# A change to a kernel

A Trainium2 kernel in Tile for eight cores. Each change is traced through the code before it is run; then its result is given, and at the end why.

## The inputs

From the reference program:

~~~python
D_MODEL = 1024
BATCH = 1
SEQ = 256
DEPTH = 2
EPS = 1e-6
D_FF = 4 * D_MODEL
CONV_CH = D_MODEL // 2
CONV_WIDTH = 31
ATTN_HEAD_DIM = 64
ATTN_HEADS = (D_MODEL // 2) // ATTN_HEAD_DIM
ATTN_WIDTH = ATTN_HEADS * ATTN_HEAD_DIM
MOBA_BLOCK = 256
MOBA_TOP_K = 3
MOBA_Q_CHUNK = 32
AB_IN_WIDTH = 2 * CONV_CH + 3 * ATTN_WIDTH
AB_OUT_WIDTH = CONV_CH + ATTN_WIDTH
LRU_WIDTH = D_MODEL
LRU_HEADS = 8
LRU_BLOCK = LRU_WIDTH // LRU_HEADS
LRU_CONV_WIDTH = 4
LRU_C = 8.0
N_EVEN = (DEPTH + 1) // 2
N_ODD = DEPTH // 2
kernel_name = "hybrid_conformer_moba_rglru_block"
_drawn_inputs = setup_float32
def setup_float32(seed: int = 0) -> dict:
    key = jax.random.key(0)
    ks = iter(jax.random.split(key, 32))
    f32 = jnp.float32
    def nrm(shape, fan_in):
        return jax.random.normal(next(ks), shape, f32) * (fan_in ** -0.5)
    def gain(shape):
        return 1.0 + 0.02 * jax.random.normal(next(ks), shape, f32)
    def bias(shape):
        return 0.01 * jax.random.normal(next(ks), shape, f32)
    x = jax.random.normal(next(ks), (BATCH, SEQ, D_MODEL), f32)
    a_c = jax.random.uniform(next(ks), (N_ODD, LRU_WIDTH), f32, 0.9, 0.999)
    a_base = a_c ** (1.0 / LRU_C)
    lam = jnp.log(a_base) - jnp.log1p(-a_base)
    return {
        "x": x,
        "mix_norm": gain((DEPTH, D_MODEL)),
        "mlp_norm": gain((DEPTH, D_MODEL)),
        "w_up": nrm((DEPTH, D_MODEL, D_FF), D_MODEL),
        "w_down": nrm((DEPTH, D_FF, D_MODEL), D_FF),
        "ab_w_in": nrm((N_EVEN, D_MODEL, AB_IN_WIDTH), D_MODEL),
        "ab_conv_w": nrm((N_EVEN, CONV_WIDTH, CONV_CH), CONV_WIDTH),
        "ab_ln_g": gain((N_EVEN, CONV_CH)),
        "ab_ln_b": bias((N_EVEN, CONV_CH)),
        "ab_w_out": nrm((N_EVEN, AB_OUT_WIDTH, D_MODEL), AB_OUT_WIDTH),
        "c_w_in": nrm((N_ODD, D_MODEL, 2 * LRU_WIDTH), D_MODEL),
        "c_conv_w": nrm((N_ODD, LRU_CONV_WIDTH, LRU_WIDTH), LRU_CONV_WIDTH),
        "c_conv_b": bias((N_ODD, LRU_WIDTH)),
        "c_w_r": nrm((N_ODD, LRU_HEADS, LRU_BLOCK, LRU_BLOCK), LRU_BLOCK),
        "c_b_r": bias((N_ODD, LRU_HEADS, LRU_BLOCK)),
        "c_w_i": nrm((N_ODD, LRU_HEADS, LRU_BLOCK, LRU_BLOCK), LRU_BLOCK),
        "c_b_i": bias((N_ODD, LRU_HEADS, LRU_BLOCK)),
        "c_lambda": lam,
        "c_w_out": nrm((N_ODD, LRU_WIDTH, D_MODEL), LRU_WIDTH),
        "final_norm": gain((D_MODEL,)),
    }
def setup_float32(seed=0):
    import zlib
    import numpy as np
    out = dict(_drawn_inputs(seed))
    spreads = {}
    factors = {'mix_norm': 2.85,
     'ab_ln_g': 14.1,
     'ab_ln_b': 27.884,
     'c_conv_b': 23.405,
     'c_b_r': 64.0,
     'c_b_i': 81.824,
     'final_norm': 23.476,
     'mlp_norm': 5.207}
    for name, (base, spread) in spreads.items():
        noise = np.random.default_rng([zlib.crc32(name.encode()), seed]).standard_normal(out[name].shape)
        drawn = base * np.exp(spread * noise) if base else spread * noise
        out[name] = __import__('jax').numpy.asarray(drawn.astype(out[name].dtype))
    for name, factor in factors.items():
        out[name] = (out[name] * factor).astype(out[name].dtype)
    return out
def setup_inputs():
    return {k: jnp.asarray(v).astype(jnp.bfloat16) for k, v in setup_float32(0).items()}
~~~

## The kernel

This version passes the check below.

~~~python
from concourse import mybir
import concourse.bass as bass
from concourse.masks import make_identity
AF = mybir.ActivationFunctionType
OP = mybir.AluOpType
AX = mybir.AxisListType
BF = mybir.dt.bfloat16
F32 = mybir.dt.float32
MESH = ("core_a", "core_b", "hbm")
GROUPS = [list(range(8))]
EPS = 1e-6
LOG_SET = "natural_log_exp_and_others"
def input_shard_spec():
    return {
        "w_up": (None, None, MESH),
        "w_down": (None, MESH, None),
        "ab_conv_w": (None, None, MESH),
        "ab_w_out": (None, None, "hbm"),
        "c_w_out": (None, None, "hbm"),
        "c_conv_w": (None, None, MESH),
        "c_conv_b": (None, MESH),
        "c_w_r": (None, MESH, None, None),
        "c_b_r": (None, MESH, None),
        "c_w_i": (None, MESH, None, None),
        "c_b_i": (None, MESH, None),
        "c_lambda": (None, MESH),
    }
def kernel(tc, ins, outs):
    with tc.sbuf_pool(name="sb", bufs=1) as sb, tc.psum_pool(name="ps", bufs=1) as psp:
        with tc.manual_schedule():
            body(tc, ins, outs, sb, psp)
def body(tc, ins, outs, sb, psp):
    nc = tc.nc
    V, S, P, T = nc.vector, nc.scalar, nc.gpsimd, nc.tensor
    out = outs[0]
    def st(shape, dt, name):
        return sb.tile(shape, dt, name=name)
    def bank(shape, dt, b, name):
        return psp.tile(shape, dt, name=name, tag="bank%d" % b)
    xs = st([128, 2, 1024], BF, "xs")
    nc.sync.dma_start(out=xs[:, 0, :], in_=ins["x"][0, 0:128, :])
    nc.scalar.dma_start(out=xs[:, 1, :], in_=ins["x"][0, 128:256, :])
    S.preload_act_table_set("exp_and_others")
    prA = st([16, 128], BF, "prA")
    nc.scalar.dma_start(out=prA[:], in_=ins["mix_norm"][:, :].rearrange("a (k p) -> (a k) p", p=128))
    prB = st([16, 128], BF, "prB")
    V.memset(prB[:], 0.0)
    prM = st([16, 128], BF, "prM")
    nc.scalar.dma_start(out=prB[0:15, :], in_=ins["ab_conv_w"][0, 0:30, :].rearrange("(j two) c -> j (two c)", two=2))
    nc.scalar.dma_start(out=prB[15:16, 0:64], in_=ins["ab_conv_w"][0, 30:31, :])
    pid = nc.sync.partition_id()
    half = pid % 2
    pidv = nc.vector.partition_id()
    halfv = pidv % 2
    win = st([128, 8, 5, 64], BF, "win")
    wsrc = ins["ab_w_in"][0].rearrange("(k p) (g c) -> p k g c", p=128, g=5)
    for g in (1, 0, 2, 3, 4):
        nc.sync.dma_start(out=win[:, :, g, :], in_=wsrc[:, :, g, bass.ds(pid * 64, 64)])
    nc.sync.dma_start(out=prM[:], in_=ins["mlp_norm"][:, :].rearrange("a (k p) -> (a k) p", p=128))
    lnp = st([128, 2, 4], BF, "lnp")
    nc.sync.dma_start(out=lnp[:, 0, :], in_=ins["ab_ln_g"][0].rearrange("(p b) -> p b", b=4))
    nc.sync.dma_start(out=lnp[:, 1, :], in_=ins["ab_ln_b"][0].rearrange("(p b) -> p b", b=4))
    xo = st([64, 512], BF, "xo")
    nc.sync.dma_start(out=xo[:], in_=ins["x"][0, bass.ds((pid // 2) * 64, 64), bass.ds(half * 512, 512)])
    wo0 = st([128, 8, 512], BF, "wo0")
    for h in (1, 0):
        for q in range(2):
            nc.sync.dma_start(
                out=wo0[:, 4 * h + 2 * q : 4 * h + 2 * q + 2, :],
                in_=ins["ab_w_out"][0, 512 * h : 512 * h + 512, :].rearrange("(p b) c -> p b c", b=4)[:, 2 * q : 2 * q + 2, :],
            )
    prC = st([8, 128], BF, "prC")
    nc.sync.dma_start(out=prC[0:4, :], in_=ins["c_conv_w"][0])
    for r, nm in ((4, "c_conv_b"), (7, "c_lambda")):
        nc.sync.dma_start(out=prC[r : r + 1, :], in_=ins[nm][:, :])
    for r, nm in ((5, "c_b_r"), (6, "c_b_i")):
        nc.sync.dma_start(out=prC[r : r + 1, :], in_=ins[nm][:, 0, :])
    wup = [st([128, 8, 512], BF, "wup%d" % i) for i in range(2)]
    wdn = [st([128, 4, 1024], BF, "wdn%d" % i) for i in range(2)]
    cwi = st([128, 8, 2, 128], BF, "cwi")
    wri = st([128, 2, 128], BF, "wri")
    wo1 = st([128, 8, 512], BF, "wo1")
    gf = st([128, 256], BF, "gf")
    gate_n = [0]
    def gate(t):
        P.memset(t, 0.0)
    def load_up(i, k0):
        nc.sync.dma_start(out=wup[i][:, k0 : k0 + 2, :], in_=ins["w_up"][i, 128 * k0 : 128 * k0 + 256, :].rearrange("(k p) c -> p k c", p=128))
    def load_dn(i, f):
        nc.sync.dma_start(out=wdn[i][:, f, :], in_=ins["w_down"][i, 128 * f : 128 * f + 128, :])
    def load_cwi():
        csrc = ins["c_w_in"][0].rearrange("(k p) (g c) -> p k g c", p=128, g=2)
        for g in (1, 0):
            for q in range(2):
                nc.sync.dma_start(out=cwi[:, 4 * q : 4 * q + 4, g, :], in_=csrc[:, 4 * q : 4 * q + 4, g, bass.ds(pid * 128, 128)])
        nc.sync.dma_start(out=wri[:, 0, :], in_=ins["c_w_r"][0, 0])
        nc.sync.dma_start(out=wri[:, 1, :], in_=ins["c_w_i"][0, 0])
    def load_wo1():
        for q in range(4):
            nc.sync.dma_start(out=wo1[:, 2 * q : 2 * q + 2, :], in_=ins["c_w_out"][0, 256 * q : 256 * q + 256, :].rearrange("(r p) c -> p r c", p=128))
    def load_gf():
        for q in range(4):
            nc.sync.dma_start(
                out=gf[32 * q : 32 * q + 32, :],
                in_=ins["final_norm"][256 * q : 256 * q + 256].partition_broadcast(32),
            )
    zc = st([64, 4, 2, 64], BF, "zc")
    ya = st([64, 4, 2, 64], BF, "ya")
    zcr = st([128, 4, 64], BF, "zcr")
    yar = st([128, 4, 64], BF, "yar")
    xg = [st([128, 4, 64], BF, "xg%d" % i) for i in range(2)]
    hx = [[st([128, 8, 64], BF, "hx%d_%d" % (i, p)) for p in range(4)] for i in range(2)]
    dn = [[st([128, 8, 2, 32], BF, "dn%d_%d" % (i, p)) for p in range(4)] for i in range(2)]
    dr = [[st([128, 8, 2, 32], BF, "dr%d_%d" % (i, p)) for p in range(4)] for i in range(2)]
    x2b = st([128, 8, 32], BF, "x2b")
    cx = st([128, 4, 8, 2, 32], BF, "cx")
    r2 = st([128, 32], F32, "r2")
    rb2 = st([128, 8, 32], F32, "rb2")
    yc = st([128, 4, 2, 64], BF, "yc")
    ycr = st([128, 8, 64], BF, "ycr")
    fo = st([128, 256], BF, "fo")
    fr = [st([32, 8, 256], BF, "fr%d" % q) for q in range(4)]
    shared = [zcr, yar, *hx[0], *hx[1], *dr[0], *dr[1], rb2, ycr, *fr, cx]
    with tc.collective(replica_groups=GROUPS, shared_outs=[t[:] for t in shared], sems=len(shared) + 3) as cc:
        sem_of = {id(t): s for t, s in zip(shared, cc.sems)}
        cx_sems = cc.sems[len(shared) - 1 :]
        def send(dst, src, pat, kind="rearrange", **kw):
            send_to(dst[:], sem_of[id(dst)], src, pat, kind, **kw)
        def send_to(dst, s, src, pat, kind="rearrange", **kw):
            inc = cc.remote_dma_broadcast_einops(dst, src, remote_sem=s, **{kind: pat}, **kw)
            cc.wait_inc(s, inc, acquire=[dst])
        idb = st([128, 128], BF, "idb")
        make_identity(nc, idb[:])
        onesb = st([128, 128], BF, "onesb")
        V.memset(onesb[:], 1.0)
        wrm = st([128, 512], BF, "wrm")
        V.memset(wrm[:], 0.0)
        nwarm = [0]
        def warm(n, cols=256):
            nwarm[0] += 1
            pwm = bank([128, 512], F32, 7, "pwm%d" % nwarm[0])
            for _ in range(n):
                T.matmul(pwm[:, 0:cols], onesb[:], wrm[:, 0:cols], start=True, stop=True)
        epst = st([128, 1], F32, "epst")
        V.memset(epst[:], EPS)
        nhalf = st([128, 2], F32, "nhalf")
        V.memset(nhalf[:], -0.5)
        quart = st([128, 1], F32, "quart")
        V.memset(quart[:], 0.25)
        stab = st([128, 8], F32, "stab")
        for h in range(8):
            V.memset(stab[:, h : h + 1], 2.0 ** -(h + 1))
        slope = st([128, 1], F32, "slope")
        V.tensor_copy(slope[:], stab[:, bass.ds(pidv, 1)])
        idf = st([128, 128], F32, "idf")
        V.tensor_copy(idf[:], idb[:])
        id2 = st([128, 64], F32, "id2")
        V.tensor_scalar(id2[0:64, :], idf[0:64, 0:64], 0.5, None, op0=OP.mult)
        V.tensor_scalar(id2[64:128, :], idf[64:128, 64:128], 0.5, None, op0=OP.mult)
        dist = st([128, 384], F32, "dist")
        P.iota(dist[:, 0:128], [[1, 128]], base=0, channel_multiplier=-1, allow_small_or_imprecise_dtypes=True)
        P.iota(dist[:, 128:384], [[1, 256]], base=-128, channel_multiplier=-1, allow_small_or_imprecise_dtypes=True)
        bias0 = st([128, 384], BF, "bias0")
        V.tensor_scalar(bias0[:], dist[:], slope[:], None, op0=OP.mult)
        bias = st([128, 384], BF, "bias")
        P.affine_select(bias[:, 0:128], bias0[:, 0:128], [[-1, 128]], OP.is_ge, -1e30, base=0, channel_multiplier=1)
        P.affine_select(bias[:, 128:384], bias0[:, 128:384], [[-1, 256]], OP.is_ge, -1e30, base=128, channel_multiplier=1)
        onesf = st([128, 128], F32, "onesf")
        P.memset(onesf[:], 1.0)
        onel = st([128, 128], BF, "onel")
        P.memset(onel[:], 1.0 / 512)
        z2 = st([128, 288], BF, "z2")
        P.memset(z2[:], 0.0)
        xp = st([128, 260], BF, "xp")
        P.memset(xp[:], 0.0)
        ssq = st([128, 3], F32, "ssq")
        junk0 = st([128, 1024], BF, "junk0")
        junk1 = st([128, 1024], BF, "junk1")
        S.activation(junk0[:], xs[:, 0, :], AF.Square, scale=1.0 / 32, accum_out=ssq[:, 0:1])
        S.activation(junk0[:, 0:512], xs[:, 1, 0:512], AF.Square, scale=1.0 / 32, accum_out=ssq[:, 1:2])
        V.scalar_tensor_tensor(
            junk1[:, 0:512], xs[:, 1, 512:1024], 1.0 / 1024, xs[:, 1, 512:1024], op0=OP.mult, op1=OP.mult, accum_out=ssq[:, 2:3]
        )
        rx = st([128, 2], F32, "rx")
        sse = st([128, 2], F32, "sse")
        P.tensor_tensor(sse[:, 0:1], ssq[:, 0:1], epst[:], op=OP.add)
        P.tensor_tensor(rx[:, 0:1], sse[:, 0:1], nhalf[:, 0:1], op=OP.pow)
        V.scalar_tensor_tensor(sse[:, 1:2], ssq[:, 1:2], EPS, ssq[:, 2:3], op0=OP.add, op1=OP.add)
        P.tensor_tensor(rx[:, 1:2], sse[:, 1:2], nhalf[:, 0:1], op=OP.pow)
        pxb = [bank([128, 3, 256], BF, b, "px%d" % b) for b in (0, 1, 5)]
        def px(k):
            return pxb[k // 3][:, k % 3, :]
        warm(5)
        prAT = st([128, 16], F32, "prAT")
        ppa = bank([128, 16], BF, 2, "ppa")
        prBT = st([128, 16], F32, "prBT")
        ppb = bank([128, 16], BF, 4, "ppb")
        for i in range(2):
            for k in range(8):
                T.transpose(px(k)[:, 128 * i : 128 * i + 128], xs[:, i, 128 * k : 128 * k + 128], idb[:])
            if i == 0:
                T.transpose(ppa[:], prA[:], idb[0:16, 0:16])
        T.transpose(ppb[:], prB[:], idb[0:16, 0:16])
        V.tensor_copy(prAT[:], ppa[:])
        V.tensor_copy(prBT[:], ppb[:])
        warm(4)
        def gmix(a, k):
            return prAT[:, 8 * a + k : 8 * a + k + 1]
        xt = st([128, 8, 256], BF, "xt")
        dg = st([128, 2, 128], F32, "dg")
        dve_k = (0, 1, 2, 6, 7)
        for k in range(8):
            if k in dve_k:
                V.tensor_scalar(xt[:, k, :], px(k), gmix(0, k), None, op0=OP.mult)
            else:
                S.activation(xt[:, k, :], px(k), AF.Copy, scale=gmix(0, k))
            if k in (1, 2):
                V.tensor_scalar(dg[:, k - 1, :], idf[:], rx[:, k - 1 : k], None, op0=OP.mult)
        dd = st([128, 16, 64], BF, "dd")
        P.tensor_tensor(
            dd[:],
            id2[:].unsqueeze(1).broadcast_to([128, 16, 64]),
            prBT[:].unsqueeze(2).broadcast_to([128, 16, 64]),
            op=OP.mult,
        )
        def gmlp(a, k):
            return prMT[:, 8 * a + k : 8 * a + k + 1]
        prMT = st([128, 16], F32, "prMT")
        def scale_w(w, k, g, eng):
            if eng is S:
                S.activation(w, w, AF.Copy, scale=g)
            else:
                eng.tensor_scalar(w, w, g, None, op0=OP.mult)
        def scale_up(i, k, eng):
            scale_w(wup[i][:, k, :], k, gmlp(i, k), eng)
        korder = (0, 3, 1, 4, 2, 5, 6, 7)
        pvg = bank([128, 256], F32, 3, "pvg")
        for n, k in enumerate(korder):
            T.matmul(pvg[:], win[:, k, 0:2, :], xt[:, k, :], start=(n == 0), stop=(n == 7))
        prb = bank([128, 256], F32, 6, "prb")
        for i in range(2):
            T.matmul(prb[:, 128 * i : 128 * i + 128], onesf[:], dg[:, i, :], start=True, stop=True)
        rbx = st([128, 256], F32, "rbx")
        S.copy(rbx[:], prb[:])
        pqk = bank([128, 256], F32, 4, "pqk")
        for k in range(8):
            T.matmul(pqk[:], win[:, k, 2:4, :], xt[:, k, :], start=(k == 0), stop=(k == 7))
        psc = bank([128, 384], F32, 5, "psc")
        gt = st([64, 256], F32, "gt")
        V.tensor_tensor(gt[:], pvg[64:128, :], rbx[64:128, :], op=OP.mult)
        S.activation(gt[:], gt[:], AF.Tanh, scale=0.5)
        vt = st([64, 256], F32, "vt")
        V.tensor_tensor(vt[:], pvg[0:64, :], rbx[0:64, :], op=OP.mult)
        qT = st([64, 256], BF, "qT")
        kT = st([64, 256], BF, "kT")
        for h in range(2):
            hs_ = slice(128 * h, 128 * h + 128)
            V.scalar_tensor_tensor(z2[0:64, 30 + 128 * h : 158 + 128 * h], gt[:, hs_], 1.0, vt[:, hs_], op0=OP.add, op1=OP.mult)
            V.scalar_tensor_tensor(z2[64:128, 29 + 128 * h : 157 + 128 * h], gt[:, hs_], 1.0, vt[:, hs_], op0=OP.add, op1=OP.mult)
        V.scalar_tensor_tensor(qT[:], pqk[0:64, :], 0.125, rbx[0:64, :], op0=OP.mult, op1=OP.mult)
        V.tensor_tensor(kT[:], pqk[64:128, :], rbx[64:128, :], op=OP.mult)
        T.matmul(psc[:, 0:128], idb[:], bias[:, 0:128], start=True, stop=False, skip_group_check=True)
        T.matmul(psc[:, 128:384], idb[:], bias[:, 128:384], start=False, stop=False, skip_group_check=True)
        pv = bank([128, 2, 64], F32, 2, "pv")
        for i in range(2):
            for k in range(8):
                T.matmul(pv[:, i, :], xt[:, k, 128 * i : 128 * i + 128], win[:, k, 4, :], start=(k == 0), stop=(k == 7))
        vb = st([128, 2, 64], BF, "vb")
        for i in range(2):
            S.activation(vb[:, i, :], pv[:, i, :], AF.Copy, scale=rx[:, i : i + 1])
        S.preload_act_table_set(LOG_SET)
        pxo = bank([128, 4, 64], BF, 1, "pxo")
        for k in range(4):
            T.transpose(pxo[:, k, :], xo[:, 128 * k : 128 * k + 128], idb[0:64, 0:64])
        ppm = bank([128, 16], BF, 3, "ppm")
        T.transpose(ppm[:], prM[:], idb[0:16, 0:16])
        xres = st([128, 4, 64], F32, "xres")
        S.copy(xres[:], pxo[:])
        S.copy(prMT[:], ppm[:])
        lnf = st([128, 2, 4], F32, "lnf")
        S.copy(lnf[:], lnp[:])
        pcv = [bank([64, 128], F32, b, "pcv%d" % b) for b in (6, 0)]
        def dup_half(dst, src, h, eng):
            d = dst[:, 2 * h : 2 * h + 2, :, :]
            a = src[:].rearrange("p (s t) -> p s t", s=2).unsqueeze(2).broadcast_to([64, 2, 2, 64])
            if eng is S:
                S.copy(d, a)
            else:
                V.tensor_copy(d, a)
        for h in range(2):
            for j in range(16):
                T.matmul(pcv[h][:], dd[:, j, :], z2[:, 128 * h + 2 * j : 128 * h + 2 * j + 128], start=(j == 0), stop=(j == 15))
            dup_half(zc, pcv[h], h, (V, S)[h])
        T.matmul(psc[:, 128:384], qT[:, 128:256], kT[:], start=False, stop=True, skip_group_check=True)
        T.matmul(psc[:, 0:128], qT[:, 0:128], kT[:, 0:128], start=False, stop=True, skip_group_check=True)
        send(zcr, zc[:].rearrange("p s d t -> p (s d) t"), "R (a b) S t -> S (R a) b t", sizes={"b": 4})
        gate(wup[0][0:1, 0, 0:1])
        for k0 in (0, 4, 2, 6):
            load_up(0, k0)
        nmx = st([128, 2], F32, "nmx")
        sm = st([128, 2], F32, "sm")
        rs = st([128, 2], F32, "rs")
        pe = st([128, 384], BF, "pe")
        sl = (slice(0, 128), slice(128, 384))
        for i in (1, 0):
            V.tensor_reduce(nmx[:, i : i + 1], psc[:, sl[i]], axis=AX.X, op=OP.max, negate=True)
            S.activation(pe[:, sl[i]], psc[:, sl[i]], AF.Exp, bias=nmx[:, i : i + 1], accum_out=sm[:, i : i + 1])
        warm(6)
        zsq = st([128, 4, 64], BF, "zsq")
        V.tensor_tensor(zsq[:], zcr[:], zcr[:], op=OP.mult)
        pst = bank([128, 2, 64], F32, 2, "pst")
        pst2 = bank([128, 64], F32, 6, "pst2")
        for b in range(4):
            T.matmul(pst[:, 0, :], onel[:], zcr[:, b, :], start=(b == 0), stop=(b == 3))
        for b in range(4):
            T.matmul(pst2[:], onel[:], zsq[:, b, :], start=(b == 0), stop=(b == 3))
        mu = st([128, 64], F32, "mu")
        var = st([128, 64], F32, "var")
        ppt = bank([128, 3, 128], BF, 1, "ppt")
        pt = st([128, 3, 128], BF, "pt")
        zd = st([128, 4, 64], F32, "zd")
        rstd = st([128, 64], F32, "rstd")
        def bc_b(ap):
            return ap.unsqueeze(1).broadcast_to([128, 4, 64])
        def probs(i):
            V.tensor_scalar(pe[:, sl[i]], pe[:, sl[i]], rs[:, i : i + 1], None, op0=OP.mult)
            for j in ((1, 2), (0,))[1 - i]:
                T.transpose(ppt[:, j, :], pe[:, 128 * j : 128 * j + 128], idb[:])
        V.tensor_copy(mu[:], pst[:, 0, :])
        P.tensor_tensor(zd[:], zcr[:], bc_b(mu[:]), op=OP.subtract)
        P.tensor_tensor(zd[:], zd[:], lnf[:, 0, :].unsqueeze(2).broadcast_to([128, 4, 64]), op=OP.mult)
        V.reciprocal(rs[:, 1:2], sm[:, 1:2])
        V.tensor_tensor(var[:], mu[:], mu[:], op=OP.mult)
        probs(1)
        V.tensor_tensor(var[:], pst2[:], var[:], op=OP.subtract)
        V.reciprocal(rs[:, 0:1], sm[:, 0:1])
        V.tensor_scalar(var[:], var[:], 0.0, None, op0=OP.max)
        probs(0)
        S.activation(rstd[:], var[:], AF.Ln, bias=epst[:])
        S.activation(rstd[:], rstd[:], AF.Exp, scale=-0.5)
        S.preload_act_table_set("silu_and_others")
        V.tensor_copy(pt[:], ppt[:])
        warm(4)
        po = [bank([64, 128], F32, b, "po%d" % b) for b in (3, 4)]
        T.matmul(po[1][:], vb[:, 0, :], pt[:, 1, :], start=True, stop=False)
        T.matmul(po[1][:], vb[:, 1, :], pt[:, 2, :], start=False, stop=True)
        T.matmul(po[0][:], vb[:, 0, :], pt[:, 0, :], start=True, stop=True)
        dup_half(ya, po[1], 1, S)
        dup_half(ya, po[0], 0, S)
        send(yar, ya[:].rearrange("p s d t -> p (s d) t"), "R (a b) S t -> S (R a) b t", sizes={"b": 4})
        gate(wdn[0][0:1, 0, 0:1])
        for f in (0, 1):
            load_dn(0, f)
        V.tensor_tensor(zd[:], zd[:], bc_b(rstd[:]), op=OP.mult)
        V.tensor_tensor(zd[:], zd[:], lnf[:, 1, :].unsqueeze(2).broadcast_to([128, 4, 64]), op=OP.add)
        ycv = st([128, 4, 64], BF, "ycv")
        S.activation(ycv[:], zd[:], AF.Silu)
        for k in (0, 4):
            scale_up(0, k, V)
        warm(6)
        def out_proj(i, w, rhs_of, groups, res, before=None):
            pw = [bank([128, 64], F32, (0, 5, 2, 4)[m], "pw%d_%d" % (i, m)) for m in range(4)]
            for gi, grp in enumerate(groups):
                if gi and before:
                    before()
                for m in range(4):
                    for n, kt in enumerate(grp):
                        T.matmul(
                            pw[m][:], w[:, kt, 128 * m : 128 * m + 128], rhs_of(kt),
                            start=(gi == 0 and n == 0), stop=(gi == len(groups) - 1 and n == len(grp) - 1),
                        )
                    if gi == len(groups) - 1:
                        V.tensor_tensor(xg[i][:, m, :], pw[m][:], res[:, m, :], op=OP.add)
                        send(hx[i][m], xg[i][:, m, :], "R p t -> S p R t", "repeat")
        def own_x1(i):
            x1 = st([128, 2, 4, 32], F32, "x1_%d" % i)
            for m in range(4):
                V.tensor_copy(x1[:, :, m, :], hx[i][m][:, bass.ds((pidv // 2) * 2, 2), bass.ds(halfv * 32, 32)])
            return x1[:].rearrange("p a m t -> p (a m) t")
        def up(i):
            pz = [bank([128, 256], F32, (1, 3, 4, 6)[f], "pz%d_%d" % (i, f)) for f in range(4)]
            hid = [st([128, 256], BF, "hid%d_%d" % (i, f)) for f in range(4)]
            ks = [(0, 0), (4, 1), (1, 0), (5, 1), (2, 0), (6, 1), (3, 0), (7, 1)]
            def mm(f, n):
                k, c = ks[n]
                T.matmul(
                    pz[f][:],
                    wup[i][:, k, 128 * f : 128 * f + 128],
                    hx[i][k % 4][:, c::2, :],
                    start=(n == 0),
                    stop=(n == 7),
                )
            for n in range(4):
                for f in range(4):
                    mm(f, n)
            x1 = own_x1(i)
            sq = st([128, 8, 32], BF, "sq1_%d" % i)
            P.tensor_tensor(sq[:], x1, x1, op=OP.mult)
            for f in range(4):
                for n in range(4, 8):
                    mm(f, n)
                rl = st([128, 256], F32, "rl%d_%d" % (i, f))
                S.activation(rl[:], pz[f][:], AF.Relu)
                V.scalar_tensor_tensor(hid[f][:], pz[f][:], 0.0, rl[:], op0=OP.max, op1=OP.mult)
            return hid, x1, sq
        def down(i, hid, x1, sq, extra):
            pd = {}
            def mm(m, f):
                if f == 0:
                    pd[m] = bank([128, 256], F32, (0, 5, 7, 1, 3, 4, 6, 0)[m], "pd%d_%d" % (i, m))
                T.matmul(pd[m][:], wdn[i][:, f, 128 * m : 128 * m + 128], hid[f][:], start=(f == 0), stop=(f == 3))
            def evac(m):
                src = pd[m][:].rearrange("p (s t) -> p s t", s=8)
                dst = dn[i][m // 2][:, :, m % 2, :]
                if m % 2 == 0:
                    S.copy(dst, src)
                else:
                    V.tensor_copy(dst, src)
                    send(dr[i][m // 2], dn[i][m // 2][:], "R p S m t -> S p R m t")
            for f in range(4):
                for m in range(4):
                    mm(m, f)
            vv = st([128, 32], F32, "vv%d" % i)
            rq = st([128, 32], F32, "rq%d" % i)
            xm = st([128, 8, 32], F32, "xm%d" % i)
            pm = bank([128, 32], F32, 2, "pm%d" % i)
            for k in range(8):
                T.matmul(pm[:], onesb[:], sq[:, k, :], start=(k == 0), stop=(k == 7))
            for m in range(4):
                evac(m)
            V.tensor_scalar(vv[:], pm[:], 1.0 / 1024, EPS, op0=OP.mult, op1=OP.add)
            V.tensor_tensor(xm[:], x1, bc_m(vv[:], 8), op=OP.mult)
            for m in range(4, 8):
                for f in range(4):
                    mm(m, f)
                evac(m)
                if m == 5:
                    V.reciprocal(rq[:], vv[:])
                if m < 7:
                    extra(m)
            return rq, xm
        def reduce_piece(i, p, xm):
            psu = bank([128, 2, 32], F32, (2, 5, 1, 3)[p], "psu%d_%d" % (i, p))
            if p == 3:
                T.matmul(psu[:], idf[:], xm[:, 2 * p : 2 * p + 2, :], start=True, stop=False)
            for r in range(8):
                T.matmul(psu[:], idb[:], dr[i][p][:, r, :, :], start=(p < 3 and r == 0), stop=(p == 3 and r == 7))
            if p < 3:
                T.matmul(psu[:], idf[:], xm[:, 2 * p : 2 * p + 2, :], start=False, stop=True)
            return psu
        def bc_m(ap, n):
            return ap.unsqueeze(1).broadcast_to([128, n, 32])
        def rhs0(kt):
            return ycv[:, kt, :] if kt < 4 else yar[:, kt - 4, :]
        out_proj(0, wo0, rhs0, ((4, 5, 6, 7), (0, 1, 2, 3)), xres, lambda: warm(6))
        gate(wdn[0][0:1, 2, 0:1])
        for f in (2, 3):
            load_dn(0, f)
        load_cwi()
        for k in (1, 5, 2, 6, 3, 7):
            scale_up(0, k, S if k in (5, 3) else V)
        S.preload_act_table_set(LOG_SET)
        prCT = st([128, 8], F32, "prCT")
        ppc = bank([128, 8], BF, 1, "ppc")
        T.transpose(ppc[:], prC[:], idb[0:8, 0:8])
        V.tensor_copy(prCT[:], ppc[:])
        warm(8)
        hid, x1, sq = up(0)
        lam = prCT[:, 7:8]
        ch = st([128, 4], F32, "ch")
        bh = st([128, 2], F32, "bh")
        dc = st([128, 4, 128], BF, "dc")
        V.tensor_scalar(ch[:, 0:1], lam, -1.0, 0.0, op0=OP.mult, op1=OP.max)
        V.scalar_tensor_tensor(ch[:, 1:2], lam, -1.0, lam, op0=OP.mult, op1=OP.min)
        V.tensor_scalar(bh[:], prCT[:, 5:7], 0.5, None, op0=OP.mult)
        S.activation(ch[:, 2:3], ch[:, 1:2], AF.Exp)
        S.activation(ch[:, 2:3], ch[:, 2:3], AF.Ln, bias=1.0)
        def extra0(m):
            ks = ((0, 1, 2), (3, 4, 5), (6, 7))[m - 4]
            for k in ks:
                scale_w(cwi[:, k, :, :], k, gmix(1, k), S if k in (1, 4) else V)
        rq, xm = down(0, hid, x1, sq, extra0)
        V.tensor_tensor(ch[:, 2:3], ch[:, 2:3], ch[:, 0:1], op=OP.add)
        V.tensor_scalar(ch[:, 3:4], ch[:, 2:3], -4.0, None, op0=OP.mult)
        P.tensor_tensor(
            dc[:],
            idf[:].unsqueeze(1).broadcast_to([128, 4, 128]),
            prCT[:, 0:4].unsqueeze(2).broadcast_to([128, 4, 128]),
            op=OP.mult,
        )
        sq2 = st([128, 8, 32], BF, "sq2")
        pxr = bank([128, 256], F32, 4, "pxr")
        pg = bank([128, 256], F32, 6, "pg")
        pm2 = bank([128, 32], F32, 0, "pm2")
        def cmm(p):
            for g, ps in ((1, pxr), (0, pg)):
                for k in (2 * p, 2 * p + 1):
                    T.matmul(ps[:], cwi[:, k, g, :], cx[:, p, :, k % 2, :], start=(k == 0), stop=(k == 7))
        def smm(p):
            for k in (2 * p, 2 * p + 1):
                T.matmul(pm2[:], onesb[:], sq2[:, k, :], start=(k == 0), stop=(k == 7))
        for p in range(4):
            psu = reduce_piece(0, p, xm)
            if p >= 2:
                smm(p - 2)
            if p < 3:
                warm(1)
            ms = slice(2 * p, 2 * p + 2)
            V.tensor_tensor(x2b[:, ms, :], psu[:], bc_m(rq[:], 2), op=OP.mult)
            send_to(cx[:, p], cx_sems[p], x2b[:, ms, :], "R p m t -> S p R m t", "repeat")
            S.activation(sq2[:, ms, :], x2b[:, ms, :], AF.Square, scale=1.0 / 32)
        smm(2)
        cmm(0)
        smm(3)
        S.activation(r2[:], pm2[:], AF.Ln, bias=epst[:])
        S.activation(r2[:], r2[:], AF.Exp, scale=-0.5)
        S.preload_act_table_set("exp_and_others")
        send(rb2, r2[:], "R p t -> S p R t", "repeat")
        gate(wo1[0:1, 0, 0:1])
        load_wo1()
        for k0 in (0, 4, 2, 6):
            load_up(1, k0)
        load_gf()
        cmm(1)
        cmm(2)
        cmm(3)
        warm(3)
        rbf = rb2[:].rearrange("p r t -> p (r t)")
        gh = st([128, 256], F32, "gh")
        xc = st([128, 256], BF, "xc")
        gs = st([128, 256], F32, "gs")
        sg = st([128, 2, 256], F32, "sg")
        aa = st([128, 256], F32, "aa")
        a2 = st([128, 256], F32, "a2")
        mt = st([128, 256], F32, "mt")
        ix = st([128, 256], F32, "ix")
        gg = st([128, 256], BF, "gg")
        hs = [st([128, 128], (F32, BF)[h], "hs%d" % h) for h in range(2)]
        pc4 = [bank([128, 128], F32, b, "pc4_%d" % b) for b in (2, 0)]
        pri = [bank([128, 2, 128], F32, b, "pri%d" % b) for b in (5, 1)]
        C0 = 2.0 * 0.7978845608028654
        C1 = C0 * 4 * 0.044715
        H = (slice(0, 128), slice(128, 256))
        for h in range(2):
            V.tensor_tensor(xp[:, 3 + 128 * h : 131 + 128 * h], pxr[:, H[h]], rbf[:, H[h]], op=OP.mult)
            for j in range(4):
                T.matmul(pc4[h][:], dc[:, j, :], xp[:, j + 128 * h : j + 128 * h + 128], start=(j == 0), stop=(j == 3))
        V.scalar_tensor_tensor(gh[:], pg[:], 0.5, rbf, op0=OP.mult, op1=OP.mult)
        P.tensor_tensor(gs[:], gh[:], gh[:], op=OP.mult)
        for h in range(2):
            V.tensor_scalar(xc[:, H[h]], pc4[h][:], prCT[:, 4:5], None, op0=OP.add)
            for j in range(2):
                T.matmul(pri[h][:, j, :], wri[:, j, :], xc[:, H[h]], start=True, stop=True)
        warm(24)
        for h in range(2):
            S.activation(sg[:, 0, H[h]], pri[h][:, 0, :], AF.Tanh, scale=0.5, bias=bh[:, 0:1])
            S.activation(sg[:, 1, H[h]], pri[h][:, 1, :], AF.Tanh, scale=0.5, bias=bh[:, 1:2])
            S.activation(aa[:, H[h]], sg[:, 0, H[h]], AF.Exp, scale=ch[:, 3:4], bias=ch[:, 3:4])
            if h == 0:
                V.scalar_tensor_tensor(gs[:], gs[:], C0 / C1, gh[:], op0=OP.add, op1=OP.mult)
            V.scalar_tensor_tensor(ix[:, H[h]], sg[:, 1, H[h]], 1.0, xc[:, H[h]], op0=OP.add, op1=OP.mult)
            V.tensor_tensor(a2[:, H[h]], aa[:, H[h]], aa[:, H[h]], op=OP.mult)
            if h == 0:
                S.activation(gs[:], gs[:], AF.Tanh, scale=C1)
        S.preload_act_table_set("sqrt_and_others")
        V.scalar_tensor_tensor(gg[:], gs[:], 1.0, gh[:], op0=OP.add, op1=OP.mult)
        for h in range(2):
            S.activation(mt[:, H[h]], a2[:, H[h]], AF.Sqrt, scale=-0.25, bias=quart[:])
        dup = lambda t: t.rearrange("p (s t) -> p s t", s=2).unsqueeze(2).broadcast_to([128, 2, 2, 64])
        for h in range(2):
            V.tensor_tensor(ix[:, H[h]], ix[:, H[h]], mt[:, H[h]], op=OP.mult)
        for h in range(2):
            V.tensor_tensor_scan(
                hs[h][:], aa[:, H[h]], ix[:, H[h]], 0.0 if h == 0 else hs[0][:, 127:128], op0=OP.mult, op1=OP.add
            )
        for h in range(2):
            V.tensor_tensor(yc[:, 2 * h : 2 * h + 2, :, :], dup(hs[h][:]), dup(gg[:, H[h]]), op=OP.mult)
        send(ycr, yc[:].rearrange("p s d t -> p (s d) t"), "R p S t -> S p R t")
        res1 = st([128, 4, 64], F32, "res1")
        for a in range(2):
            V.tensor_copy(
                res1[:, 2 * a : 2 * a + 2, :].rearrange("p m (r t) -> p m r t", r=2),
                cx[:, bass.ds(halfv * 2 + a, 1), bass.ds((pidv // 2) * 2, 2), :, :].rearrange("p o r m t -> p (o m) r t"),
            )
        for k in (0, 4, 2, 6):
            scale_up(1, k, V)
        for k in (1, 5, 3, 7):
            scale_up(1, k, S)
        warm(24)
        out_proj(1, wo1, lambda kt: ycr[:, kt, :], (range(8),), res1)
        gate(wdn[1][0:1, 0, 0:1])
        for f in range(4):
            load_dn(1, f)
        warm(8)
        hid, x3, sq3 = up(1)
        rq, xm = down(1, hid, x3, sq3, lambda m: None)
        pft = bank([128, 256], BF, 4, "pft")
        pms = bank([128, 1], F32, 6, "pms")
        sq4 = st([128, 8, 4, 32], BF, "sq4")
        x4 = st([128, 8, 32], BF, "x4")
        def fin_t(p):
            for mi in range(2):
                T.transpose(pft[32 * p : 32 * p + 32, 128 * mi : 128 * mi + 128], x4[:, 2 * p + mi, :], idb[:])
        def fin_s(p):
            for m in (2 * p, 2 * p + 1):
                T.matmul(pms[:], sq4[:, m, :, :], onesb[:, 0:1], start=(m == 0), stop=(m == 7))
        for p in range(4):
            psu = reduce_piece(1, p, xm)
            if p >= 2:
                fin_t(p - 2)
                fin_s(p - 2)
            ms = slice(2 * p, 2 * p + 2)
            V.tensor_tensor(x4[:, ms, :], psu[:], bc_m(rq[:], 2), op=OP.mult)
            S.activation(sq4[:, ms, :, :], x4[:, ms, :].unsqueeze(2).broadcast_to([128, 2, 4, 32]), AF.Square, scale=1.0 / 32)
        for p in (2, 3):
            fin_t(p)
            fin_s(p)
        rf = st([128, 1], F32, "rf")
        S.activation(rf[:], pms[:], AF.Sqrt, bias=epst[:])
        V.reciprocal(rf[:], rf[:])
        V.scalar_tensor_tensor(fo[:], pft[:], rf[:], gf[:], op0=OP.mult, op1=OP.mult)
        for q in range(4):
            send(fr[q], fo[32 * q : 32 * q + 32, :], "R p c -> S p R c", "repeat")
        for q in range(4):
            (nc.sync, nc.scalar)[q % 2].dma_start(
                out=out[0, :, 256 * q : 256 * q + 256].rearrange("(r t) c -> t r c", t=32),
                in_=fr[q][:],
            )
~~~

## The check

Each version is built for the chip and then run in the instruction-level simulator with its race detector on. The run must end, and the outputs must be finite and agree with the reference within bounds. A version can fail by a data race, a semaphore race, a deadlock, NaN or inf, wrong values, a read of memory that it has not written, or a refusal by the build. The simulator fills memory that was never written with NaN and refuses most reads of bytes that still belong to an earlier tile. Tile gives a tile its slot at its first write; tiles of one tag take their slots in the order in which the code first writes them, while other ready work may be reordered; a deadlock over slots is found when the kernel is built.

## Change 1, to the kernel above

~~~diff
--- before.py
+++ after.py
@@ -62,6 +62,12 @@
     nc.sync.dma_start(out=lnp[:, 1, :], in_=ins["ab_ln_b"][0].rearrange("(p b) -> p b", b=4))
     xo = st([64, 512], BF, "xo")
     nc.sync.dma_start(out=xo[:], in_=ins["x"][0, bass.ds((pid // 2) * 64, 64), bass.ds(half * 512, 512)])
+    prC = st([8, 128], BF, "prC")
+    nc.sync.dma_start(out=prC[0:4, :], in_=ins["c_conv_w"][0])
+    for r, nm in ((4, "c_conv_b"), (7, "c_lambda")):
+        nc.sync.dma_start(out=prC[r : r + 1, :], in_=ins[nm][:, :])
+    for r, nm in ((5, "c_b_r"), (6, "c_b_i")):
+        nc.sync.dma_start(out=prC[r : r + 1, :], in_=ins[nm][:, 0, :])
     wo0 = st([128, 8, 512], BF, "wo0")
     for h in (1, 0):
         for q in range(2):
@@ -69,12 +75,6 @@
                 out=wo0[:, 4 * h + 2 * q : 4 * h + 2 * q + 2, :],
                 in_=ins["ab_w_out"][0, 512 * h : 512 * h + 512, :].rearrange("(p b) c -> p b c", b=4)[:, 2 * q : 2 * q + 2, :],
             )
-    prC = st([8, 128], BF, "prC")
-    nc.sync.dma_start(out=prC[0:4, :], in_=ins["c_conv_w"][0])
-    for r, nm in ((4, "c_conv_b"), (7, "c_lambda")):
-        nc.sync.dma_start(out=prC[r : r + 1, :], in_=ins[nm][:, :])
-    for r, nm in ((5, "c_b_r"), (6, "c_b_i")):
-        nc.sync.dma_start(out=prC[r : r + 1, :], in_=ins[nm][:, 0, :])
     wup = [st([128, 8, 512], BF, "wup%d" % i) for i in range(2)]
     wdn = [st([128, 4, 1024], BF, "wdn%d" % i) for i in range(2)]
     cwi = st([128, 8, 2, 128], BF, "cwi")
@@ -170,9 +170,8 @@
         onel = st([128, 128], BF, "onel")
         P.memset(onel[:], 1.0 / 512)
         z2 = st([128, 288], BF, "z2")
-        P.memset(z2[:], 0.0)
+        V.memset(z2[:], 0.0)
         xp = st([128, 260], BF, "xp")
-        P.memset(xp[:], 0.0)
         ssq = st([128, 3], F32, "ssq")
         junk0 = st([128, 1024], BF, "junk0")
         junk1 = st([128, 1024], BF, "junk1")
@@ -187,9 +186,9 @@
         P.tensor_tensor(rx[:, 0:1], sse[:, 0:1], nhalf[:, 0:1], op=OP.pow)
         V.scalar_tensor_tensor(sse[:, 1:2], ssq[:, 1:2], EPS, ssq[:, 2:3], op0=OP.add, op1=OP.add)
         P.tensor_tensor(rx[:, 1:2], sse[:, 1:2], nhalf[:, 0:1], op=OP.pow)
-        pxb = [bank([128, 3, 256], BF, b, "px%d" % b) for b in (0, 1, 5)]
+        pxb = [bank([128, 3, 256], BF, b, "px%d" % b) for b in (0, 1, 5, 3)]
         def px(k):
-            return pxb[k // 3][:, k % 3, :]
+            return pxb[3][:, 0, :] if k == 7 else pxb[k // 3][:, k % 3, :]
         warm(5)
         prAT = st([128, 16], F32, "prAT")
         ppa = bank([128, 16], BF, 2, "ppa")
@@ -202,20 +201,31 @@
                 T.transpose(ppa[:], prA[:], idb[0:16, 0:16])
         T.transpose(ppb[:], prB[:], idb[0:16, 0:16])
         V.tensor_copy(prAT[:], ppa[:])
-        V.tensor_copy(prBT[:], ppb[:])
-        warm(4)
+        warm(3)
         def gmix(a, k):
             return prAT[:, 8 * a + k : 8 * a + k + 1]
         xt = st([128, 8, 256], BF, "xt")
         dg = st([128, 2, 128], F32, "dg")
-        dve_k = (0, 1, 2, 6, 7)
-        for k in range(8):
-            if k in dve_k:
+        prb = bank([128, 256], F32, 6, "prb")
+        rbx = st([128, 256], F32, "rbx")
+        def xt_evac(k, eng):
+            if eng is S:
+                S.activation(xt[:, k, :], px(k), AF.Copy, scale=gmix(0, k))
+            else:
                 V.tensor_scalar(xt[:, k, :], px(k), gmix(0, k), None, op0=OP.mult)
-            else:
-                S.activation(xt[:, k, :], px(k), AF.Copy, scale=gmix(0, k))
-            if k in (1, 2):
-                V.tensor_scalar(dg[:, k - 1, :], idf[:], rx[:, k - 1 : k], None, op0=OP.mult)
+        for k in (3, 4, 5):
+            xt_evac(k, S)
+        xt_evac(0, V)
+        V.tensor_scalar(dg[:, 0, :], idf[:], rx[:, 0:1], None, op0=OP.mult)
+        V.tensor_copy(prBT[:], ppb[:])
+        xt_evac(1, V)
+        V.tensor_scalar(dg[:, 1, :], idf[:], rx[:, 1:2], None, op0=OP.mult)
+        xt_evac(2, V)
+        xt_evac(6, V)
+        for i in range(2):
+            T.matmul(prb[:, 128 * i : 128 * i + 128], onesf[:], dg[:, i, :], start=True, stop=True)
+        S.copy(rbx[:], prb[:])
+        xt_evac(7, S)
         dd = st([128, 16, 64], BF, "dd")
         P.tensor_tensor(
             dd[:],
@@ -234,14 +244,9 @@
         def scale_up(i, k, eng):
             scale_w(wup[i][:, k, :], k, gmlp(i, k), eng)
         korder = (0, 3, 1, 4, 2, 5, 6, 7)
-        pvg = bank([128, 256], F32, 3, "pvg")
+        pvg = bank([128, 256], F32, 2, "pvg")
         for n, k in enumerate(korder):
             T.matmul(pvg[:], win[:, k, 0:2, :], xt[:, k, :], start=(n == 0), stop=(n == 7))
-        prb = bank([128, 256], F32, 6, "prb")
-        for i in range(2):
-            T.matmul(prb[:, 128 * i : 128 * i + 128], onesf[:], dg[:, i, :], start=True, stop=True)
-        rbx = st([128, 256], F32, "rbx")
-        S.copy(rbx[:], prb[:])
         pqk = bank([128, 256], F32, 4, "pqk")
         for k in range(8):
             T.matmul(pqk[:], win[:, k, 2:4, :], xt[:, k, :], start=(k == 0), stop=(k == 7))
@@ -261,7 +266,7 @@
         V.tensor_tensor(kT[:], pqk[64:128, :], rbx[64:128, :], op=OP.mult)
         T.matmul(psc[:, 0:128], idb[:], bias[:, 0:128], start=True, stop=False, skip_group_check=True)
         T.matmul(psc[:, 128:384], idb[:], bias[:, 128:384], start=False, stop=False, skip_group_check=True)
-        pv = bank([128, 2, 64], F32, 2, "pv")
+        pv = bank([128, 2, 64], F32, 0, "pv")
         for i in range(2):
             for k in range(8):
                 T.matmul(pv[:, i, :], xt[:, k, 128 * i : 128 * i + 128], win[:, k, 4, :], start=(k == 0), stop=(k == 7))
@@ -272,14 +277,18 @@
         pxo = bank([128, 4, 64], BF, 1, "pxo")
         for k in range(4):
             T.transpose(pxo[:, k, :], xo[:, 128 * k : 128 * k + 128], idb[0:64, 0:64])
-        ppm = bank([128, 16], BF, 3, "ppm")
-        T.transpose(ppm[:], prM[:], idb[0:16, 0:16])
+        ppm = bank([128, 24], BF, 7, "ppm")
+        T.transpose(ppm[:, 0:16], prM[:], idb[0:16, 0:16])
+        T.transpose(ppm[:, 16:24], prC[:], idb[0:8, 0:8])
         xres = st([128, 4, 64], F32, "xres")
         S.copy(xres[:], pxo[:])
-        S.copy(prMT[:], ppm[:])
+        S.copy(prMT[:], ppm[:, 0:16])
+        prCT = st([128, 8], F32, "prCT")
+        S.copy(prCT[:], ppm[:, 16:24])
+        P.memset(xp[:], 0.0)
         lnf = st([128, 2, 4], F32, "lnf")
         S.copy(lnf[:], lnp[:])
-        pcv = [bank([64, 128], F32, b, "pcv%d" % b) for b in (6, 0)]
+        pcv = [bank([64, 128], F32, b, "pcv%d" % b) for b in (6, 3)]
         def dup_half(dst, src, h, eng):
             d = dst[:, 2 * h : 2 * h + 2, :, :]
             a = src[:].rearrange("p (s t) -> p s t", s=2).unsqueeze(2).broadcast_to([64, 2, 2, 64])
@@ -460,10 +469,6 @@
         for k in (1, 5, 2, 6, 3, 7):
             scale_up(0, k, S if k in (5, 3) else V)
         S.preload_act_table_set(LOG_SET)
-        prCT = st([128, 8], F32, "prCT")
-        ppc = bank([128, 8], BF, 1, "ppc")
-        T.transpose(ppc[:], prC[:], idb[0:8, 0:8])
-        V.tensor_copy(prCT[:], ppc[:])
         warm(8)
         hid, x1, sq = up(0)
         lam = prCT[:, 7:8]
~~~

### Trace

1. Hunks in order.
 - The `prC` tile and its five sync DMAs move ahead of `wo0`.
 - The `z2` memset moves from Pool to Vector. The `xp` memset leaves its early place.
 - `pxb` gains a fourth tile on tag bank3, and `px(7)` maps to it.
 - `warm(4)` becomes `warm(3)`. The `xt`/`dg`/`prBT` block is reordered, k=7 goes to Scalar, and `prb` (bank 6) and `rbx` move ahead of `pvg`.
 - `pvg` goes from bank 3 to 2, and `pv` from 2 to 0.
 - `ppm` goes to bank 7 with 24 columns and takes the `prC` transpose. `prCT` is written by Scalar, and the `xp` memset lands here.
 - `pcv[1]` goes from bank 0 to 3.
 - The old `ppc` (bank 1) block is removed.

2. `prC`: is every byte written before the earlier read? Rows 0:4 come from `c_conv_w`, row 4 from `c_conv_b`, 7 from `c_lambda`, and 5 and 6 from the two biases. That is all 8 rows of 128. None of these loads depends on compute, so for `prC` the new read, `T.transpose(ppm[:, 16:24], prC[:], idb[0:8, 0:8])`, waits only on the loads. The sync queue holds no gated DMA before them, since the first gated load, `load_up(0, k0)`, comes after the `zcr` send. Closed.

3. `z2`: who zeros the edges? `V.memset(z2[:], 0.0)` covers 288 columns. Later Vector writes fill 30..285 on partitions 0:64 and 29..284 on 64:128. The last read, h=1 j=15, spans 128+30=158 to 286, inside the tile. The memset precedes these writes in code, and Tile orders same-engine overlaps. bf16 into SBUF is legal on Vector.

4. `xp`: does the zeroing still precede its use? `P.memset(xp[:], 0.0)` stands after `S.copy(prCT[:], ...)`. The first other access is `V.tensor_tensor(xp[:, 3 + 128 * h : 131 + 128 * h], ...)` near the end of layer 1's input projection. The code order gives memset, then write, so columns 0:3 hold zero. On Pool the memset follows `dd` and precedes `zd`, and it waits on nothing. Closed.

5. `px`: k=0,1,2 use bank 0, 3,4,5 bank 1, 6 bank 5 slot 0, and 7 bank 3 slot 0. For i=0,k=0 the transpose writes columns 0:128 of bank 0. For i=1,k=7 it writes 128:256 of bank 3. Each read covers 256 columns, all written. A [128,3,256] bf16 tile is 1536 bytes, under the 2 KiB bank. The unwritten slots (bank 5 slots 1 and 2, bank 3 slots 1 and 2) have no reader.

6. Can two engines meet in a bank there? Vector reads bank 2 (`ppa`), banks 0 and 5 (k=0,1,2 and 6) and bank 4 (`ppb`). Scalar reads banks 1 and 3 and then `prb` in 6. PE writes 7, 6 and then 2. The Trainium skill's PSUM page says any two engines in one bank and quadrant at once raise a collision. Here the concurrent readers use different banks, and PE reuse of a bank is a new tile that waits for the old one's release.

7. Is there a cycle in the reordered block? Scalar: Squares, `xt` 3,4,5, `rbx`, `xt` 7. Vector: `prAT`, `xt` 0, `dg` 0, `prBT`, `xt` 1, `dg` 1, `xt` 2, `xt` 6. PE: transposes, `warm(3)`, two `prb` matmuls, then `pvg`. Now `rbx` waits on `prb`, which waits on `dg` 1, which waits on Pool's `rx`. That waits on `sse`, whose Vector add comes before `prAT` and whose Scalar Squares come before `xt` 3. Pool's earlier `affine_select` waits on Vector's `bias0`, also earlier. `dd` waits on `prBT`, and no step before `prBT` needs `dd`. Every edge points backwards in code. `xt` 7 then waits only for Scalar's turn, and `pvg` takes k=7 last.

8. `prb` has two groups in one bank, one after the other. The second `start=True` clears bits, not data, as the skill's PSUM page states, and the first group is already complete. Columns 0:128 survive. `pv` follows the same pattern: i=0 finishes eight matmuls before i=1 starts.

9. Tags in order of first write.
 - Bank 0: `px0`, `pv`, `pw0_0`. `pv` waits for `xt` 0,1,2; `pw0_0` waits for the `vb` activations.
 - Bank 1: `px1`, `pxo`, `ppt`, `pz0_0`. With `ppc` gone, `pz0_0` waits for `V.tensor_copy(pt[:], ppt[:])`.
 - Bank 2: `ppa`, `pvg`, `pst`. `pvg` waits for `prAT`; `pst` waits for `gt` and `vt`.
 - Bank 3: `px3`, `pcv3`, `po3`. `pcv3` waits for `xt` 7; `po3` waits for Scalar's `dup_half(zc, pcv[1], 1, S)`.
 - Bank 4: `ppb`, `pqk`. `prBT` comes before any Vector work that needs `pqk`.
 - Bank 5: `px5`, `psc`. It waits for `xt` 6.
 - Bank 6: `prb`, `pcv6`, `pst2`. `pcv6` waits for `rbx`.
 - Bank 7: `pwm1`, `pwm2`, `ppm`, `pwm3`. `pwm3` waits for two Scalar copies.
 Each release stands earlier in the code than the next tile's first write.

10. Does `ppm` in bank 7 risk a hang? PE writes it after `pxo`. Scalar reads `xres`, `prMT`, `prCT`, then `lnf`, needing only `xo`, `prM`, `prC` and `lnp` loads. The later `dup_half` for h=1 on Scalar sits behind these and no earlier PE work needs it. No cycle.

11. Are the `ppm` transposes well formed? Output columns 0:16 and 16:24 are bf16 with even counts at offsets 0 and 32 bytes, so pairs are aligned words and the second leaves the first alone. Scalar may read bf16 from PSUM and write F32 SBUF. Shapes [128,16] and [128,8] match `prMT` and `prCT`.

12. Are the moved `prCT` values used under the same name? `lam = prCT[:, 7:8]`, `prCT[:, 5:7]`, `prCT[:, 0:4]` and `prCT[:, 4:5]` all come after the copy, with unchanged columns. `scale_up` reads `prMT`, still written before layer 0's up weights are scaled.

13. Forecast: no fault was found. The riskiest new access is Scalar's read of `px(7)` in bank 3, followed by the `pcv3` matmuls in the same bank; the tile release behind `xt_evac(7, S)` orders it. The arithmetic is unchanged apart from which engine scales k=7 and copies `prCT`. The version should pass.

Verdict before the run: it passes the check (chance of passing: 90 in 100).

### Result

The version passed the check.

## Why change 1 passed

A near version read memory that it had not written, or went out of bounds:

~~~text
concourse.bass_interp.WorkerFailure: Worker process crashed during simulation: 1 (exit code 1), 2 (exit code 1), 3 (exit code 1), 4 (exit code 1), 6 (exit code 1), 8 (exit code 1)
Worker 1 raised RuntimeError: Attempt to read data for sbuf tensor xp_241 (id: 80) accessed memory that's partially uninitialized
(The other workers' errors are in this exception's `raised`, and on stderr.)
~~~

From that version to this one:

~~~diff
--- before.py
+++ after.py
@@ -63,4 +63,10 @@
     xo = st([64, 512], BF, "xo")
     nc.sync.dma_start(out=xo[:], in_=ins["x"][0, bass.ds((pid // 2) * 64, 64), bass.ds(half * 512, 512)])
+    prC = st([8, 128], BF, "prC")
+    nc.sync.dma_start(out=prC[0:4, :], in_=ins["c_conv_w"][0])
+    for r, nm in ((4, "c_conv_b"), (7, "c_lambda")):
+        nc.sync.dma_start(out=prC[r : r + 1, :], in_=ins[nm][:, :])
+    for r, nm in ((5, "c_b_r"), (6, "c_b_i")):
+        nc.sync.dma_start(out=prC[r : r + 1, :], in_=ins[nm][:, 0, :])
     wo0 = st([128, 8, 512], BF, "wo0")
     for h in (1, 0):
@@ -70,10 +76,4 @@
                 in_=ins["ab_w_out"][0, 512 * h : 512 * h + 512, :].rearrange("(p b) c -> p b c", b=4)[:, 2 * q : 2 * q + 2, :],
             )
-    prC = st([8, 128], BF, "prC")
-    nc.sync.dma_start(out=prC[0:4, :], in_=ins["c_conv_w"][0])
-    for r, nm in ((4, "c_conv_b"), (7, "c_lambda")):
-        nc.sync.dma_start(out=prC[r : r + 1, :], in_=ins[nm][:, :])
-    for r, nm in ((5, "c_b_r"), (6, "c_b_i")):
-        nc.sync.dma_start(out=prC[r : r + 1, :], in_=ins[nm][:, 0, :])
     wup = [st([128, 8, 512], BF, "wup%d" % i) for i in range(2)]
     wdn = [st([128, 4, 1024], BF, "wdn%d" % i) for i in range(2)]
@@ -278,9 +278,13 @@
         for k in range(4):
             T.transpose(pxo[:, k, :], xo[:, 128 * k : 128 * k + 128], idb[0:64, 0:64])
-        ppm = bank([128, 16], BF, 3, "ppm")
-        T.transpose(ppm[:], prM[:], idb[0:16, 0:16])
+        ppm = bank([128, 24], BF, 7, "ppm")
+        T.transpose(ppm[:, 0:16], prM[:], idb[0:16, 0:16])
+        T.transpose(ppm[:, 16:24], prC[:], idb[0:8, 0:8])
         xres = st([128, 4, 64], F32, "xres")
         S.copy(xres[:], pxo[:])
-        S.copy(prMT[:], ppm[:])
+        S.copy(prMT[:], ppm[:, 0:16])
+        prCT = st([128, 8], F32, "prCT")
+        S.copy(prCT[:], ppm[:, 16:24])
+        P.memset(xp[:], 0.0)
         lnf = st([128, 2, 4], F32, "lnf")
         S.copy(lnf[:], lnp[:])
@@ -466,8 +470,4 @@
             scale_up(0, k, S if k in (5, 3) else V)
         S.preload_act_table_set(LOG_SET)
-        prCT = st([128, 8], F32, "prCT")
-        ppc = bank([128, 8], BF, 1, "ppc")
-        T.transpose(ppc[:], prC[:], idb[0:8, 0:8])
-        V.tensor_copy(prCT[:], ppc[:])
         warm(8)
         hid, x1, sq = up(0)
~~~

The easiest place to break is `xp`. The change deletes the early `P.memset(xp[:], 0.0)`, and `xp` holds the causal padding of the four-tap convolution. Vector writes only `xp[:, 3 + 128 * h : 131 + 128 * h]`, that is columns 3..130 and 131..258. The matmuls read `xp[:, j + 128 * h : j + 128 * h + 128]`: for h=0, j=0, 1 and 2 start at columns 0, 1 and 2. Columns 0..2 have no other writer. The line that keeps them right is the `P.memset(xp[:], 0.0)` placed after `S.copy(prCT[:], ppm[:, 16:24])`. It precedes the Vector writes in code, so Tile orders the overlap.

The near version has neither memset. The message names the tensor, "sbuf tensor xp_241 ... partially uninitialized", which fits three unwritten columns in an otherwise written read. It does not name the reader; the h=0 conv matmuls are likely the first. The deciding rule, that a read such as this one of `xp` must find written bytes, comes from the message; the missing writer is shown by the code. In the original passing kernel the early Pool memset gave the zeros.

The `prC` and `ppm` moves are in the same diff but do not touch `xp`. The passing run raised no fault in them.

On a chip. No chip run of this version is shown, and a pass in the simulator leaves that open.

The trace in hindsight. Step 4 decided it: it named the memset's new place, the first other access and the zeros in columns 0:3.

Step 6 is false in "Scalar reads banks 1 and 3 and then `prb` in 6": the code runs `S.copy(rbx[:], prb[:])` before `xt_evac(7, S)`, so the order is banks 1, 6, 3, as step 7 has it. Step 10 is false in "Scalar reads `xres`, `prMT`, `prCT`, then `lnf`": Scalar writes those four and reads `pxo`, `ppm` and `lnp`.

The other recounted numbers hold. No step rested on a left-out line. The pass settles for the simulator the doubts over tag order, the bank 7 `ppm` and the reordered Scalar work.

To carry over. When an early memset of a padded buffer is deleted or moved, list the columns that the later writes cover and the columns that each shifted read takes. The padding needs a writer still standing before the first read.
